# A change to a kernel

A Trainium2 kernel in Tile for eight cores. Each change is traced through the code before it is run; then its result is given, and at the end why.

## The inputs

From the reference program:

~~~python
D_MODEL = 1024
BATCH = 1
SEQ = 1024
DEPTH = 1
CHUNK = 64
MIX_WIDTH = D_MODEL
CONV_WIDTH = MIX_WIDTH // 2
CONV_KERNEL = 31
HGRN_WIDTH = MIX_WIDTH - CONV_WIDTH
HGRN_HEAD_DIM = 128
HGRN_HEADS = HGRN_WIDTH // HGRN_HEAD_DIM
IN_WIDTH = 2 * CONV_WIDTH + 4 * HGRN_WIDTH
D_FF = -(-8 * D_MODEL // (3 * 256)) * 256
N_MOD = 6
EPS = 1e-6
kernel_name = "hymba_conformer_hgrn2_adaln_block"
_drawn_inputs = setup_float32
def setup_float32(seed: int = 0) -> dict:
    key = jax.random.key(0)
    ks = jax.random.split(key, 20)
    nrm = lambda k, shape, s: jax.random.normal(k, shape, jnp.float32) * s
    gain = lambda k, shape: 1.0 + nrm(k, shape, 0.05)
    return {
        "x": nrm(ks[0], (BATCH, SEQ, D_MODEL), 1.0),
        "c": nrm(ks[1], (BATCH, D_MODEL), 1.0),
        "w_ada": nrm(ks[2], (DEPTH, D_MODEL, N_MOD * D_MODEL), D_MODEL ** -0.5),
        "b_ada": nrm(ks[3], (DEPTH, N_MOD * D_MODEL), 0.02),
        "g_pre_mix": gain(ks[4], (DEPTH, D_MODEL)),
        "g_post_mix": gain(ks[5], (DEPTH, D_MODEL)),
        "w_in": nrm(ks[6], (DEPTH, D_MODEL, IN_WIDTH), D_MODEL ** -0.5),
        "conv_w": nrm(ks[7], (DEPTH, CONV_KERNEL, CONV_WIDTH), CONV_KERNEL ** -0.5),
        "conv_b": nrm(ks[8], (DEPTH, CONV_WIDTH), 0.02),
        "conv_ln_g": gain(ks[9], (DEPTH, CONV_WIDTH)),
        "conv_ln_b": nrm(ks[10], (DEPTH, CONV_WIDTH), 0.02),
        "hgrn_lower_bounds": nrm(ks[11], (DEPTH, HGRN_WIDTH), 0.1),
        "hgrn_norm_g": gain(ks[12], (DEPTH, HGRN_HEAD_DIM)),
        "w_out": nrm(ks[13], (DEPTH, MIX_WIDTH, D_MODEL), MIX_WIDTH ** -0.5),
        "g_pre_ffn": gain(ks[14], (DEPTH, D_MODEL)),
        "g_post_ffn": gain(ks[15], (DEPTH, D_MODEL)),
        "w_ffn_in": nrm(ks[16], (DEPTH, D_MODEL, 2 * D_FF), D_MODEL ** -0.5),
        "w_ffn_out": nrm(ks[17], (DEPTH, D_FF, D_MODEL), D_FF ** -0.5),
    }
def setup_float32(seed=0):
    import zlib
    import numpy as np
    out = dict(_drawn_inputs(seed))
    spreads = {}
    factors = {'conv_b': 6.503, 'conv_ln_g': 2.985, 'conv_ln_b': 8.0, 'hgrn_norm_g': 3.073}
    for name, (base, spread) in spreads.items():
        noise = np.random.default_rng([zlib.crc32(name.encode()), seed]).standard_normal(out[name].shape)
        drawn = base * np.exp(spread * noise) if base else spread * noise
        out[name] = __import__('jax').numpy.asarray(drawn.astype(out[name].dtype))
    for name, factor in factors.items():
        out[name] = (out[name] * factor).astype(out[name].dtype)
    return out
def setup_inputs():
    return {k: jnp.asarray(v).astype(jnp.bfloat16) for k, v in setup_float32(0).items()}
~~~

## The kernel

This version passes the check below.

~~~python
import concourse.bass as bass
import concourse.tile as tile
from concourse import mybir
from concourse.libnrt import (
    TRN2_NUM_CORES_PER_NODE,
    PhysicalAddress,
    get_dma_mask_from_physical,
    logical_to_physical_core_id,
)
BF = mybir.dt.bfloat16
F32 = mybir.dt.float32
I16 = mybir.dt.int16
AF = mybir.ActivationFunctionType
OP = mybir.AluOpType
ALL = [list(range(8))]
EIGHT = ("core_a", "core_b", "hbm")
EPS = 1e-6
P = 128
NODE = TRN2_NUM_CORES_PER_NODE
HALF = 1408
GROUPS = ((0, 4), (4, 4), (8, 3))
def input_shard_spec():
    return {
        "c": (None, EIGHT),
        "w_ada": (None, EIGHT, None),
        "w_ffn_out": (None, "hbm", None),
    }
def phys_of(node_id_4):
    return [logical_to_physical_core_id(lg, node_id_4, trn_type="TRN2") for lg in range(NODE)]
def kernel(tc, ins, outs):
    nc = tc.nc
    x = ins["x"][0]
    out = outs[0]
    V, S, T, G, SY = nc.vector, nc.scalar, nc.tensor, nc.gpsimd, nc.sync
    w_in = ins["w_in"][0].rearrange("(k p) n -> p k n", p=P)
    w_out = ins["w_out"][0].rearrange("(k p) n -> p k n", p=P)
    w_fi = ins["w_ffn_in"][0].rearrange("(k p) n -> p k n", p=P)
    w_fo = ins["w_ffn_out"][0].rearrange("(k p) n -> p k n", p=P)
    same = phys_of(0) == phys_of(1)
    narms = NODE if same else 4 * NODE
    def dep(frm, to):
        tc.add_manual_dep(frm.ins, to.ins.name, mybir.DependencyInfo(mybir.DependencyClass.Sync, mybir.DependencyReason.DATA), reason="")
    ET = mybir.EngineType
    with (
        tc.manual_schedule(engines={ET.PE, ET.DVE, ET.Activation, ET.Pool, ET.SP}),
        tc.sbuf_pool(name="cst", bufs=1) as cst,
        tc.sbuf_pool(name="wt", bufs=9) as wt,
        tc.sbuf_pool(name="act", bufs=1) as act,
        tc.sbuf_pool(name="db", bufs=2) as db,
        tc.psum_pool(name="ps", bufs=8) as psp,
    ):
        def bank(shape, dt=F32, name="bank"):
            return psp.tile(shape, dt, name=name, tag="bank")
        hist = []
        small = []
        FLY = (4, 3)
        def psize(ap):
            n = 1
            for d in ap.shape:
                n *= d
            return max(1, round(2 * n / 262144))
        def load(dst, src, gate=None, fly=0):
            size = psize(dst)
            i = SY.dma_start(out=dst, in_=src)
            k, have = len(hist), 0
            while k > 0 and have < (fly or (FLY[0] if len(hist) < 12 else FLY[1])):
                k -= 1
                have += hist[k][1]
            if k > 0:
                dep(i, hist[k - 1][0])
            if gate is not None:
                dep(i, gate)
            hist.append((i, size))
            if small:
                small.pop(0)()
            return i
        def wtile(src, kk, n, name, gate=None, pieces=2):
            t = wt.tile([P, 8 * 512], BF, name=name, tag="w8")
            v = t[:, 0:kk * n].rearrange("p (k n) -> p k n", k=kk)
            st = (kk + pieces - 1) // pieces
            for a in range(0, kk, st):
                b = min(kk, a + st)
                load(v[:, a:b, :], src[:, a:b, :], gate)
                gate = None
            return v
        class Coll:
            def __init__(self, stream, outs_, n=1):
                self.cm = tc.collective(replica_groups=ALL, shared_outs=outs_, sems=n, stream=stream)
                self.cc = self.cm.__enter__()
            def gather(self, recv, send, pat):
                self.cc.remote_dma_broadcast_einops(recv[:], send[:], remote_sem=self.cc.sems[0], repeat=pat)
                self.cc.wait_inc(self.cc.sems[0], 16, acquire=[recv[:]])
                self.close()
            def close(self):
                self.cm.__exit__(None, None, None)
        mr1 = cst.tile([P, 8, 16], F32, name="mr1")
        mr2 = cst.tile([P, 8, 32], F32, name="mr2")
        br = cst.tile([32, P], F32, name="br")
        Sg = act.tile([P, 8, 512], BF, name="Sg", tag="Sg")
        hp = [act.tile([P, 4, P], BF, name=f"hp{i}") for i in range(2)]
        c_m1 = Coll("m1", [mr1[:]])
        wa = act.tile([P, 2048], BF, name="wa", tag="x2")
        ccol = cst.tile([P, 1], BF, name="ccol")
        mhalf = cst.tile([P, 4], F32, name="mhalf")
        V.memset(mhalf[:], -0.5)
        ce = cst.tile([P, 1], F32, name="ce")
        S.activation(ce[:], mhalf[:, 0:1], AF.Exp)
        S.dma_start(out=ccol[:], in_=ins["c"].rearrange("a (p f) -> p (a f)", f=1), allow_slow_non_contiguous=True)
        S.dma_start(out=wa[:, 0:1024], in_=ins["w_ada"][0][:, 0:1024])
        offs = {}
        def rows(names, t, eng):
            row = 0
            for nm in names:
                n = ins[nm].shape[1] // P
                go = lambda o=t[row:row + n, :], nm=nm: eng.dma_start(out=o, in_=ins[nm][0].rearrange("(r p) -> r p", p=P))
                go() if eng is S else small.append(go)
                offs[nm] = (t, row, n)
                row += n
        prmA = cst.tile([56, P], BF, name="prmA")
        rows(("b_ada", "g_pre_mix"), prmA, S)
        pid_s = SY.partition_id()
        xt = cst.tile([P, 1024], BF, name="xt")
        xh = act.tile([32, 1024], BF, name="xh", tag="res")
        cwr = cst.tile([32, 512], BF, name="cwr")
        V.memset(cwr[:], 0.0)
        SY.dma_start(out=xt[:], in_=x[bass.ds(pid_s * 128, 128), :])
        SY.dma_start(out=xh[:], in_=x[bass.ds(((pid_s + 7) % 8) * 128 + 96, 32), :])
        SY.dma_start(out=wa[:, 1024:2048], in_=ins["w_ada"][0][:, 1024:2048])
        w_f = wt.tile([P, 8, 512], BF, name="w_f", tag="w8")
        load(w_f[:, :, 0:256], w_in[:, :, 1536:1792])
        load(w_f[:, 0:4, 256:512], w_in[:, 0:4, 1792:2048])
        def win(c0, name, pc=1, fly=0):
            t = wt.tile([P, 8, 512], BF, name=name, tag="w8")
            for h in range(2):
                for k in range(0, 8, 8 // pc):
                    load(t[:, k:k + 8 // pc, h * 256:h * 256 + 256], w_in[:, k:k + 8 // pc, c0 + h * 256:c0 + h * 256 + 256], None, fly)
            return t
        prmB = cst.tile([33, P], BF, name="prmB")
        cbr = cst.tile([1, 512], BF, name="cbr")
        ones = cst.tile([P, 512], BF, name="ones")
        one1 = ones[:, 0:P]
        V.memset(one1, 1.0)
        onesf = cst.tile([P, P], F32, name="onesf")
        V.memset(onesf[:], 1.0)
        V.memset(ones[:, P:512], 1.0)
        sc = cst.tile([P, 1], BF, name="sc")
        def warm(n, rhs=None):
            pw = bank([P, 512], F32, "pw")
            for _ in range(n):
                T.matmul(pw[:], lhsT=one1, rhs=ones[:] if rhs is None else rhs, start=True, stop=True)
        pw0 = bank([P, P], F32, "pw")
        for _ in range(4):
            T.matmul(pw0[:], lhsT=one1, rhs=one1, start=True, stop=True)
        warm(10)
        identf = cst.tile([P, P], F32, name="identf")
        G.affine_select(out=identf[:], in_=onesf[:], pattern=[[-1, P]], compare_op=OP.is_equal, fill=0.0, base=0, channel_multiplier=1)
        ident = cst.tile([P, P], BF, name="ident")
        V.tensor_copy(out=ident[:], in_=identf[:])
        hd = cst.tile([32, 4], F32, name="hd")
        V.tensor_reduce(out=hd[:], in_=identf[0:32, 0:32].rearrange("p (a h) -> p h a", a=8), axis=mybir.AxisListType.X, op=OP.add)
        msel = cst.tile([32, 8, 4], F32, name="msel")
        G.affine_select(out=msel[:], in_=hd[:].unsqueeze(1).to_broadcast([32, 8, 4]), pattern=[[-4, 8], [0, 4]], compare_op=OP.is_ge, fill=0.0, base=-4, channel_multiplier=1)
        ptab = cst.tile([32, 8], F32, name="ptab")
        G.affine_select(out=ptab[:], in_=onesf[0:32, 0:8], pattern=[[4, 8]], compare_op=OP.is_gt, fill=0.0, base=0, channel_multiplier=-1)
        rtab = cst.tile([P, 8, 8], F32, name="rtab")
        G.affine_select(out=rtab[:], in_=onesf[:, 0:64].rearrange("p (a b) -> p a b", a=8), pattern=[[1, 8], [-1, 8]], compare_op=OP.is_gt, fill=0.0, base=0, channel_multiplier=0)
        G.dma_start(out=cwr[0:31, :], in_=ins["conv_w"][0])
        m32 = cst.tile([P, 32], BF, name="m32")
        with nc.allow_low_precision("0/1 mask"):
            V.tensor_reduce(out=m32[:], in_=identf[:].rearrange("p (r c) -> p c r", r=4), axis=mybir.AxisListType.X, op=OP.add)
        ST = act.tile([P, 4, P], BF, name="ST")
        V.memset(ST[:], 0.0)
        m16 = cst.tile([P, P], I16, name="m16")
        m8 = cst.tile([P, P], I16, name="m8")
        mB = cst.tile([P, P], I16, name="mB")
        def pair_mask(m, lv):
            v = m[:].rearrange("p (n e) -> p n e", e=2 * lv)
            n = 64 // lv
            G.memset(m[:], 0)
            G.memset(v[:, :, lv:2 * lv], 1)
            G.affine_select(out=v, in_=v, pattern=[[-2 * lv, n], [0, 2 * lv]], compare_op=OP.is_ge, fill=0.0, base=0, channel_multiplier=1)
            G.affine_select(out=v, in_=v, pattern=[[2 * lv, n], [0, 2 * lv]], compare_op=OP.is_ge, fill=0.0, base=lv - 1, channel_multiplier=-1)
        def base_mask(m):
            v = m[:].rearrange("p (n e) -> p n e", e=8)
            G.memset(m[:], 1)
            G.affine_select(out=v, in_=v, pattern=[[-8, 16], [0, 8]], compare_op=OP.is_ge, fill=0.0, base=0, channel_multiplier=1)
            G.affine_select(out=v, in_=v, pattern=[[8, 16], [1, 8]], compare_op=OP.is_ge, fill=0.0, base=0, channel_multiplier=-1)
        pair_mask(m16, 16)
        kL = {}
        qL = {}
        for lv in (64, 32, 16, 8):
            kL[lv] = act.tile([P, 4, P], BF, name=f"k{lv}")
            qL[lv] = act.tile([P, 4, P], BF, name=f"q{lv}")
        for lv in (16, 8):
            G.memset(kL[lv][:], 0.0)
            G.memset(qL[lv][:], 0.0)
        rsv = {}
        def rstd_rows(ssq, n, scale, name, np_=P):
            v = cst.tile([P, n], F32, name=name + "_v")
            V.tensor_scalar(v[0:np_, :], ssq, scale, EPS, OP.mult, OP.add)
            r = cst.tile([P, n], F32, name=name + "_r")
            G.tensor_tensor(r[0:np_, :], v[0:np_, :], mhalf[0:np_, 0:n], OP.pow)
            rsv[name] = v
            return r[0:np_, :]
        S.activation(ce[:], ccol[:], AF.Exp, scale=-1.0)
        spw = cst.tile([P, 1], F32, name="spw")
        S.activation(spw[:], mhalf[:, 0:1], AF.Softplus)
        cr = cst.tile([P, 1], F32, name="cr")
        V.tensor_scalar(cr[:], ce[:], 1.0, None, OP.add)
        cr2 = cst.tile([P, 1], F32, name="cr2")
        V.reciprocal(cr2[:], cr[:])
        V.tensor_tensor(sc[:], ccol[:], cr2[:], OP.mult)
        pid_v = V.partition_id()
        msel2 = cst.tile([32, 32], F32, name="msel2")
        V.tensor_scalar(msel2[:], msel[:].rearrange("p a b -> p (a b)"), ptab[:, bass.ds(pid_v, 1)], None, OP.mult)
        rsel = cst.tile([P, 8], F32, name="rsel")
        V.tensor_copy(out=rsel[:], in_=rtab[:].rearrange("p a b -> p (a b)")[:, bass.ds(pid_v * 8, 8)])
        junkh = act.tile([32, 1024], BF, name="junkh", tag="hh")
        ssh = cst.tile([32, 1], F32, name="ssh")
        V.scalar_tensor_tensor(junkh[:], xh[:], 1.0, xh[:], OP.mult, OP.mult, accum_out=ssh[:])
        junk = act.tile([P, 1024], BF, name="junk", tag="junk")
        ssx = cst.tile([P, 1], F32, name="ssx")
        S.activation(junk[:], xt[:], AF.Square, accum_out=ssx[:])
        rx = rstd_rows(ssx[:], 1, 1.0 / 1024, "rx")
        prmT = {}
        def pcol(nm):
            t, o, n = offs[nm]
            return prmT[t.name][:, o:o + n]
        def ptrans(t, n, name):
            r = cst.tile([P, n], F32, name=name)
            pp = bank([P, n], BF, "pp")
            T.transpose(pp[:], t[:], ident[0:n, 0:n])
            prmT[t.name] = r
            return pp, r
        def pcopy(pp, r):
            return V.tensor_copy(out=r[:], in_=pp[:])
        modc = cst.tile([P, 48], F32, name="modc")
        def mod_mm(w, n):
            pm = bank([P, n], F32, "pm")
            for j in range(n):
                T.matmul(pm[:, j:j + 1], lhsT=w[:, j * P:(j + 1) * P], rhs=sc[:], start=True, stop=True)
            return pm
        def mod_send(pm, n, coll, recv):
            send = cst.tile([P, n], F32, name=f"ms{n}")
            V.tensor_copy(out=send[:], in_=pm[:])
            coll.gather(recv, send, "R p f -> S p R f")
        def mod_recv(recv, j0, n):
            mt = cst.tile([P, n], F32, name=f"mt{n}")
            V.tensor_reduce(out=mt[:], in_=recv[:].rearrange("p r j -> p j r"), axis=mybir.AxisListType.X, op=OP.add)
            V.tensor_tensor(modc[:, j0:j0 + n], mt[:], pcol("b_ada")[:, j0:j0 + n], OP.add)
        pm_1 = mod_mm(wa, 16)
        mod_send(pm_1, 16, c_m1, mr1)
        gz = cst.tile([P, 4], F32, name="gz")
        gate1 = V.memset(gz[:], 0.0)
        ppA = ptrans(prmA, 56, "prmAT")
        pcopy(*ppA)
        rh = rstd_rows(ssh[:], 1, 1.0 / 1024, "rh", 32)
        cwT = cst.tile([P, 4, 32], BF, name="cwT")
        pcw = bank([P, 4, 32], BF, "pcw")
        for b in range(4):
            T.transpose(pcw[:, b, :], cwr[:, b * P:(b + 1) * P], ident[0:32, 0:32])
        S.activation(cwT[:], pcw[:], AF.Copy, scale=0.5)
        wU = cst.tile([P, 4, 4, 8], BF, name="wU")
        warm(2)
        pwu = [bank([P, 4, 8], F32, "pwu") for _ in range(4)]
        for r in range(4):
            for q in range(4):
                T.matmul(pwu[r][32 * q:32 * q + 32, :, :], lhsT=ident[32 * r:32 * r + 32, 32 * r:32 * r + 32], rhs=cwT[32 * r:32 * r + 32, :, q:32:4], start=True, stop=True)
        for r in range(4):
            S.activation(wU[:, r, :, :], pwu[r][:], AF.Copy)
        dgu = [cst.tile([P, 4, 8, 32], BF, name=f"dgu{b}") for b in range(4)]
        def diag(b, eng):
            eng.tensor_tensor(dgu[b][:], wU[:, :, b, :].unsqueeze(3).to_broadcast([P, 4, 8, 32]), m32[:].unsqueeze(1).unsqueeze(1).to_broadcast([P, 4, 8, 32]), OP.mult)
        for b in range(3):
            diag(b, G)
        load(w_f[:, 4:8, 256:512], w_in[:, 4:8, 1792:2048], gate1)
        warm(2)
        small.append(lambda: SY.dma_start(out=cbr[:], in_=ins["conv_b"][:, :]))
        rows(("conv_ln_g", "conv_ln_b", "hgrn_norm_g", "g_post_mix", "g_pre_ffn", "g_post_ffn"), prmB, SY)
        w_g = win(512, "w_g")
        w_i = wtile(w_in[:, :, 2048:2560], 8, 512, "w_i")
        w_v = win(0, "w_v")
        w_q = win(1024, "w_q", 2, 5)
        wa2 = wtile(ins["w_ada"][0][:, 2048:6144].rearrange("p (k n) -> p k n", k=2), 2, 2048, "wa2")
        w_og = win(2560, "w_og", 2)
        w_o0 = wtile(w_out[:, :, 0:512], 8, 512, "w_o0", None, 4)
        w_o1 = wtile(w_out[:, :, 512:1024], 8, 512, "w_o1", None, 4)
        rxv = rsv["rx"]
        c_be = Coll("bend", [br[:]])
        xn = act.tile([P, 1024], BF, name="xn", tag="xn")
        V.tensor_scalar(xn[:], xt[:], rx, None, OP.mult)
        xhn = act.tile([32, 1024], BF, name="xhn", tag="ef")
        S.activation(xhn[:], xh[:], AF.Copy, scale=rh)
        mod_recv(mr1, 0, 16)
        A1 = cst.tile([P, 8], F32, name="A1")
        V.scalar_tensor_tensor(A1[:], modc[:, 8:16], 1.0, pcol("g_pre_mix"), OP.add, OP.mult)
        sh1 = modc[:, 0:8]
        px = [bank([P, 4, P], BF, "px") for _ in range(2)]
        for k in range(4):
            for i in (1, 0):
                T.transpose(px[i][:, k, :], xn[:, (4 * i + k) * P:(4 * i + k + 1) * P], ident[:])
        ph = bank([P, 8, 32], BF, "ph")
        for k in range(8):
            T.transpose(ph[:, k, :], xhn[:, k * P:(k + 1) * P], ident[0:32, 0:32])
        hTs = [act.tile([P, 4, 160], BF, name=f"hT{i}", tag=f"hT{i}") for i in range(2)]
        def hTk(k):
            return hTs[k // 4][:, k % 4, :]
        KORD = (4, 5, 0, 6, 1, 7, 2, 3)
        KOR2 = (0, 4, 1, 5, 2, 6, 3, 7)
        for k in KORD:
            if k < 4:
                V.tensor_scalar(hTk(k)[:, 32:160], px[0][:, k, :], A1[:, k:k + 1], sh1[:, k:k + 1], OP.mult, OP.add)
            else:
                S.activation(hTk(k)[:, 32:160], px[1][:, k - 4, :], AF.Identity, bias=sh1[:, k:k + 1], scale=A1[:, k:k + 1])
        hh = act.tile([P, 8, 32], F32, name="hh", tag="hh")
        V.tensor_tensor(hh[:], ph[:], A1[:].unsqueeze(2).to_broadcast([P, 8, 32]), OP.mult)
        for i in (1, 0):
            V.tensor_tensor(hTs[i][:, :, 0:32], hh[:, 4 * i:4 * i + 4, :], sh1[:, 4 * i:4 * i + 4].unsqueeze(2).to_broadcast([P, 4, 32]), OP.add)
        def zT(w, name, z=None, bs_=range(4)):
            z = bank([P, 4, P], F32, name) if z is None else z
            for b in bs_:
                for i, k in enumerate(KORD):
                    T.matmul(z[:, b, :], lhsT=w[:, k, b * P:(b + 1) * P], rhs=hTk(k)[:, 32:160], start=(i == 0), stop=(i == 7))
            return z
        def D(shape, name, tag="D"):
            return db.tile(shape, F32, name=name, tag=tag)
        zf = bank([P, 4, P], F32, "zf")
        for i, k in enumerate(KORD):
            for b in range(4):
                T.matmul(zf[:, b, :], lhsT=w_f[:, k, b * P:(b + 1) * P], rhs=hTk(k)[:, 32:160], start=(i == 0 and b == 0), stop=(i == 7 and b == 3))
        srst = cst.tile([P, 4, P], BF, name="srst")
        V.memset(srst[:], 1.0)
        V.memset(srst[:, :, 0:1], 0.0)
        u = act.tile([P, 4, 162], BF, name="u")
        V.memset(u[:, :, 160:162], 0.0)
        zc = act.tile([P, 512], F32, name="zc", tag="zc")
        V.tensor_scalar(zc[:], zf[:].rearrange("p h t -> p (h t)"), -20.0, None, OP.max)
        L = act.tile([P, 512], F32, name="L", tag="L")
        S.activation(L[:], zc[:], AF.Softplus, scale=-1.0)
        ce2 = cst.tile([P, 1], F32, name="ce2")
        S.activation(ce2[:], L[:, 0:1], AF.Exp)
        nb = act.tile([P, 4, P], F32, name="nb", tag="nb")
        zk = act.tile([P, 512], F32, name="zk", tag="junk")
        G.tensor_tensor(zk[:], zc[:], L[:], OP.add)
        V.tensor_tensor_scan(nb[:].rearrange("p h t -> p (h t)"), srst[:].rearrange("p h t -> p (h t)"), L[:], 0.0, OP.mult, OP.add)
        nbe = cst.tile([P, 4], F32, name="nbe")
        V.tensor_copy(out=nbe[:], in_=nb[:, :, 127])
        De = D([P, 4, P], "De")
        V.tensor_tensor(De[:], nb[:], nb[:, :, 127:128].to_broadcast([P, 4, P]), OP.subtract)
        kT = act.tile([P, 4, P], BF, name="kT")
        S.activation(kT[:].rearrange("p h t -> p (h t)"), zk[:], AF.Exp, scale=-1.0)
        Ee = db.tile([P, 4, P], BF, name="Ee", tag="E")
        S.activation(Ee[:], De[:], AF.Exp)
        EL = {}
        def level(lv, eng, tag):
            nbl = 64 // lv
            Dl = D([P, 4 * nbl, 2, lv], "Dl" + tag, tag)
            v4 = nb[:].rearrange("p h (b e s) -> p (h b) e s", e=2, s=lv)
            ref = v4[:, :, 0, lv - 1:lv].to_broadcast([P, 4 * nbl, lv])
            eng.tensor_tensor(Dl[:, :, 0, :], v4[:, :, 0, :], ref, OP.subtract)
            eng.tensor_tensor(Dl[:, :, 1, :], ref, v4[:, :, 1, :], OP.subtract)
            EL[lv] = Dl
        def level_exp(lv):
            E = act.tile([P, 4, P], BF, name=f"E{lv}")
            S.activation(E[:].rearrange("p h t -> p (h t)"), EL[lv][:].rearrange("p a b c -> p (a b c)"), AF.Exp)
            EL[lv] = E
        def half_of(t, lv, e):
            return t[:].rearrange("p h (b e s) -> p (h b) e s", e=2, s=lv)[:, :, e, :]
        def klev(lv, eng):
            eng.tensor_tensor(half_of(kL[lv], lv, 0), half_of(kT, lv, 0), half_of(EL[lv], lv, 0), OP.mult)
        level(64, V, "D")
        kt = act.tile([P, 4, P], BF, name="kt")
        V.tensor_tensor(kt[:], kT[:], Ee[:], OP.mult)
        level(16, G, "DP")
        level(8, G, "DP")
        DB = act.tile([P, 64, 8], F32, name="DB", tag="ddG")
        nbB = nb[:].rearrange("p h (b s) -> p (h b) s", s=8)
        G.tensor_tensor(DB[:], nbB, nbB[:, :, 3:4].to_broadcast([P, 64, 8]), OP.subtract)
        zg = [bank([P, 2, 160], F32, "zg") for _ in range(2)]
        for pr_ in range(2):
            for k in KORD:
                for b in (2 * pr_, 2 * pr_ + 1):
                    T.matmul(zg[pr_][:, b % 2, :], lhsT=w_g[:, k, b * P:(b + 1) * P], rhs=hTk(k), start=(k == KORD[0] and b % 2 == 0), stop=(k == KORD[7] and b % 2 == 1))
        tg = []
        for i in range(2):
            t = db.tile([P, 2, 160], F32, name="tg", tag="cg")
            S.activation(t[:], zg[i][:], AF.Tanh, scale=0.5)
            tg.append(t)
        pe_ = bank([4, P], F32, "pe_")
        T.matmul(pe_[:], lhsT=nbe[:], rhs=identf[:], start=True, stop=True)
        bs = cst.tile([4, P], F32, name="bs")
        V.tensor_copy(out=bs[:], in_=pe_[:])
        zi = bank([P, 512], F32, "zi")
        for k in range(8):
            T.matmul(zi[:], lhsT=hTk(k)[:, 32:160], rhs=w_i[:, k, :], start=(k == 0), stop=(k == 7))
        c_be.gather(br, bs, "R h k -> S (R h) k")
        c_st = Coll("st", [Sg[:]])
        level_exp(64)
        level(32, V, "D")
        level_exp(16)
        vt = act.tile([P, 512], BF, name="vt")
        S.activation(vt[:], zi[:], AF.Copy)
        level_exp(8)
        level_exp(32)
        Eq = act.tile([P, 4, P], BF, name="Eq")
        S.activation(Eq[:], nb[:], AF.Exp, scale=-1.0)
        EBk = db.tile([P, 4, P], BF, name="EBk", tag="E")
        S.activation(EBk[:].rearrange("p h t -> p (h t)"), DB[:].rearrange("p a b -> p (a b)"), AF.Exp)
        EBq = act.tile([P, 4, P], BF, name="EBq")
        S.activation(EBq[:].rearrange("p h t -> p (h t)"), DB[:].rearrange("p a b -> p (a b)"), AF.Exp, scale=-1.0)
        pkt = bank([P, 4, P], BF, "pkt")
        for h in range(4):
            T.transpose(pkt[:, h, :], kt[:, h, :], ident[:])
        ktok = act.tile([P, 4, P], BF, name="ktok")
        V.tensor_copy(out=ktok[:], in_=pkt[:])
        zv = [bank([P, 2, 160], F32, "zv") for _ in range(2)]
        def zv_block(b):
            for k in KORD:
                T.matmul(zv[b // 2][:, b % 2, :], lhsT=w_v[:, k, b * P:(b + 1) * P], rhs=hTk(k), start=(k == KORD[0]), stop=(k == KORD[7]))
        zv_block(0)
        pS = bank([P, 512], F32, "pS")
        for h in range(4):
            T.matmul(pS[:, h * P:(h + 1) * P], lhsT=ktok[:, h, :], rhs=vt[:, h * P:(h + 1) * P], start=True, stop=True)
        Ss = act.tile([P, 512], BF, name="Ss")
        V.tensor_copy(out=Ss[:], in_=pS[:])
        diag(3, G)
        c_st.gather(Sg, Ss, "R p f -> S p R f")
        c_m2 = Coll("m2", [mr2[:]])
        pair_mask(m8, 8)
        base_mask(mB)
        for b in (1, 2, 3):
            zv_block(b)
        pC = bank([P, 32], F32, "pC")
        T.matmul(pC[:], lhsT=br[:], rhs=msel2[:], start=True, stop=True)
        C0 = cst.tile([P, 32], F32, name="C0")
        S.activation(C0[:], pC[:], AF.Exp, scale=-1.0)
        S.activation(spw[:], ssx[:], AF.Silu)
        for lv in (64, 16, 32, 8):
            klev(lv, V)
        hsel = rsel[:, 0:1]
        for i in range(2):
            V.scalar_tensor_tensor(u[:, 2 * i:2 * i + 2, 0:160], tg[i][:], 1.0, zv[i][:], OP.add, OP.mult)
            V.tensor_scalar(u[:, 2 * i:2 * i + 2, 0:32], u[:, 2 * i:2 * i + 2, 0:32], hsel, None, OP.mult)
        C = cst.tile([P, 8, 4], F32, name="C")
        UA = [act.tile([P, 2, 2, 156], BF, name=f"UA{i}") for i in range(2)]
        UD = [act.tile([P, 2, 2, 156], BF, name=f"UD{i}") for i in range(2)]
        def shift(i):
            pus = []
            for r in range(4):
                pus.append(bank([P, 2, 156], F32, "pus"))
            for e in range(2):
                for r in range(4):
                    for q in range(4):
                        T.matmul(pus[r][32 * q:32 * q + 32, e, :], lhsT=ident[32 * r:32 * r + 32, 32 * r:32 * r + 32], rhs=u[32 * r:32 * r + 32, 2 * i + e, 2 + q:158 + q], start=True, stop=True)
            return pus
        def shift_evac(i, pus, eng):
            for r in range(2):
                if eng is S:
                    S.activation(UA[i][:, r, :, :], pus[r][:], AF.Copy)
                else:
                    V.tensor_copy(out=UD[i][:, r, :, :], in_=pus[2 + r][:])
        pu0 = shift(0)
        shift_evac(0, pu0, V)
        shift_evac(0, pu0, S)
        V.tensor_tensor(C[:], C0[:].rearrange("p (a b) -> p a b", a=8), rsel[:].unsqueeze(2).to_broadcast([P, 8, 4]), OP.mult)
        zq = zT(w_q, "zq", None, (0, 1))
        pu1 = shift(1)
        shift_evac(1, pu1, V)
        shift_evac(1, pu1, S)
        ppB = ptrans(prmB, 33, "prmBT")
        pcopy(*ppB)
        kB = act.tile([P, 4, P], BF, name="kB")
        V.tensor_tensor(kB[:], kT[:], EBk[:], OP.mult)
        py = bank([P, 4, P], F32, "py")
        def conv(b):
            T.matmul(py[:, b, :], lhsT=cbr[:, b * P:(b + 1) * P], rhs=ones[0:1, 0:P], start=True, stop=False)
            for j in range(8):
                for r in range(4):
                    src = UA[b // 2][:, r, b % 2, :] if r < 2 else UD[b // 2][:, r - 2, b % 2, :]
                    T.matmul(py[32 * r:32 * r + 32, b, :], lhsT=dgu[b][:, r, j, :], rhs=src[:, 4 * j:4 * j + 128], start=False, stop=(j == 7))
        zT(w_q, "zq", zq, (2, 3))
        conv(0)
        conv(1)
        conv(2)
        conv(3)
        SgP = act.tile([P, 7, 2, P], BF, name="SgP", tag="x2")
        SgD = act.tile([P, 7, P], BF, name="SgD", tag="xn")
        SgA = act.tile([P, 7, P], BF, name="SgA", tag="junk")
        def sgp(h):
            G.tensor_tensor(SgP[:, :, h, :], Sg[:, 0:7, (2 + h) * P:(3 + h) * P], C[:, 0:7, 2 + h:3 + h].to_broadcast([P, 7, P]), OP.mult)
        def sga(rs):
            for r in rs:
                S.activation(SgA[:, r, :], Sg[:, r, P:2 * P], AF.Copy, scale=C[:, r, 1:2])
        def Sgr(r, h):
            return SgD[:, r, :] if h == 0 else SgA[:, r, :] if h == 1 else SgP[:, r, h - 2, :]
        sgp(0)
        sgp(1)
        qT = act.tile([P, 4, P], BF, name="qT")
        S.activation(qT[:], zq[:], AF.Silu)
        sga(range(4))
        def qmul(lv):
            V.tensor_tensor(half_of(qL[lv], lv, 1), half_of(qT, lv, 1), half_of(EL[lv], lv, 1), OP.mult)
        for lv in (64, 32, 16, 8):
            qmul(lv)
        qB = act.tile([P, 4, P], BF, name="qB")
        V.tensor_tensor(qB[:], qT[:], EBq[:], OP.mult)
        qt = act.tile([P, 4, P], BF, name="qt")
        V.tensor_tensor(qt[:], qT[:], Eq[:], OP.mult)
        for r in range(7):
            V.tensor_scalar(SgD[:, r, :], Sg[:, r, 0:P], C[:, r, 0:1], None, OP.mult)
        yb = act.tile([P, 4, P], BF, name="yb", tag="yb")
        S.activation(yb[:], py[:], AF.Copy)
        sga(range(4, 7))
        mu = act.tile([P, P], BF, name="mu")
        yc = act.tile([P, 4, P], BF, name="yc")
        y2 = act.tile([P, 4, P], BF, name="y2", tag="y2")
        def ln_sums():
            pmu = bank([P, P], F32, "pmu")
            for b in range(4):
                T.matmul(pmu[:], lhsT=one1, rhs=yb[:, b, :], start=(b == 0), stop=(b == 3))
            V.tensor_scalar(mu[:], pmu[:], 1.0 / 512, None, OP.mult)
            V.tensor_tensor(yc[:], yb[:], mu[:].unsqueeze(1).to_broadcast([P, 4, P]), OP.subtract)
            V.tensor_tensor(y2[:], yc[:], yc[:], OP.mult)
        def ln_var():
            pv = bank([P, 1], F32, "pv")
            for b in range(4):
                T.matmul(pv[:], lhsT=y2[:, b, :], rhs=one1[:, 0:1], start=(b == 0), stop=(b == 3))
            return rstd_rows(pv[:], 1, 1.0 / 512, "rv")
        def row_diag(g_post, gate0, name):
            col = cst.tile([P, 8], F32, name=name + "c")
            V.tensor_tensor(col[:], modc[:, gate0:gate0 + 8], pcol(g_post), OP.mult)
            dd = act.tile([P, 8, P], BF, name="dd" + name, tag="ddG")
            G.affine_select(out=dd[:], in_=col[:].unsqueeze(2).to_broadcast([P, 8, P]), pattern=[[0, 8], [-1, P]], compare_op=OP.is_equal, fill=0.0, base=0, channel_multiplier=1)
            return dd
        def row_mm(dd):
            pb2 = [bank([P, 512], F32, "pb") for _ in range(2)]
            for hf in range(2):
                T.matmul(pb2[hf][:], lhsT=one1, rhs=dd[:, 4 * hf:4 * hf + 4, :].rearrange("p a b -> p (a b)"), start=True, stop=True)
            return pb2
        def row_bcast(dd, name):
            r = cst.tile([P, 1024], BF, name=name, tag=name)
            for hf in range(2):
                pb = bank([P, 512], F32, "pb")
                T.matmul(pb[:], lhsT=one1, rhs=dd[:, 4 * hf:4 * hf + 4, :].rearrange("p a b -> p (a b)"), start=True, stop=True)
                S.activation(r[:, hf * 512:hf * 512 + 512], pb[:], AF.Copy)
            return r
        def score(kk, qq):
            psB = bank([P, 4, P], F32, "psB")
            for h in range(4):
                T.matmul(psB[:, h, :], lhsT=kk[:, h, :], rhs=qq[:, h, :], start=True, stop=True)
            return psB
        def pred(m, psB):
            V.copy_predicated(ST[:], m[:].unsqueeze(1).to_broadcast([P, 4, P]), psB[:])
        psx16 = score(kL[16], qL[16])
        psx8 = score(kL[8], qL[8])
        ln_sums()
        psA = bank([P, 4, P], F32, "psA")
        for h in range(4):
            T.matmul(psA[0:64, h, 64:128], lhsT=kL[64][:, h, 0:64], rhs=qL[64][:, h, 64:128], start=True, stop=True)
            for b in range(2):
                o = 64 * b
                T.matmul(psA[o:o + 32, h, o + 32:o + 64], lhsT=kL[32][:, h, o:o + 32], rhs=qL[32][:, h, o + 32:o + 64], start=True, stop=True)
        S.activation(ST[0:64, :, 64:128], psA[0:64, :, 64:128], AF.Copy)
        S.activation(ST[0:32, :, 32:64], psA[0:32, :, 32:64], AF.Copy)
        S.activation(ST[64:96, :, 96:128], psA[64:96, :, 96:128], AF.Copy)
        psxB = score(kB, qB)
        rv = ln_var()
        pm_2 = mod_mm(wa2.rearrange("p k n -> p (k n)"), 32)
        pred(m16, psx16)
        mod_send(pm_2, 32, c_m2, mr2)
        c_h2 = Coll("h2", [hp[i][:] for i in range(2)], 2)
        ddv = act.tile([P, P], F32, name="ddv", tag="dd")
        V.tensor_scalar(ddv[:], identf[:], rv[:, 0:1], None, OP.mult)
        zo = bank([P, 4, P], F32, "zo")
        def zo_blocks(bs_):
            for b in bs_:
                for i, k in enumerate(KORD):
                    T.matmul(zo[:, b, :], lhsT=w_og[:, k, b * P:(b + 1) * P], rhs=hTk(k)[:, 32:160], start=(i == 0), stop=(i == 7))
        zo_blocks((0, 1))
        pr = bank([P, P], F32, "pr")
        T.matmul(pr[:], lhsT=onesf[:], rhs=ddv[:], start=True, stop=True)
        pred(m8, psx8)
        yn = act.tile([P, 4, P], F32, name="yn", tag="ef")
        V.tensor_tensor(yn[:], yc[:], pr[:].unsqueeze(1).to_broadcast([P, 4, P]), OP.mult)
        mixA = act.tile([P, 4, P], BF, name="mixA")
        mixB = act.tile([P, 4, P], BF, name="mixB")
        lg, lb = pcol("conv_ln_g"), pcol("conv_ln_b")
        for b in range(4):
            S.activation(mixA[:, b, :], yn[:, b, :], AF.Silu, scale=lg[:, b:b + 1], bias=lb[:, b:b + 1])
        pred(mB, psxB)
        po = bank([P, 4, P], F32, "po")
        for h in (0, 2, 1, 3):
            for r in range(7):
                T.matmul(po[:, h, :], lhsT=Sgr(r, h), rhs=qt[:, h, :], start=(r == 0 and h == 0), stop=False)
        for h in range(4):
            T.matmul(po[:, h, :], lhsT=vt[:, h * P:(h + 1) * P], rhs=ST[:, h, :], start=False, stop=(h == 3))
        mod_recv(mr2, 16, 32)
        ddG1 = row_diag("g_post_mix", 16, "G1")
        A2 = cst.tile([P, 8], F32, name="A2")
        V.scalar_tensor_tensor(A2[:], modc[:, 32:40], 1.0, pcol("g_pre_ffn"), OP.add, OP.mult)
        sh2 = modc[:, 24:32]
        osq = act.tile([P, 4, P], BF, name="osq")
        S.activation(osq[:], po[:], AF.Square)
        PIECES = ((0, 512), (512, 256), (768, 256))
        pm = [bank([P, n], F32, f"pm{i}") for i, (_, n) in enumerate(PIECES)]
        def wo_mm(i, ks):
            c0, n = PIECES[i]
            w = (w_o0, w_o1, w_o1)[i]
            for k in ks:
                mx = mixA if k < 4 else mixB
                T.matmul(pm[i][:], lhsT=mx[:, k % 4, :], rhs=w[:, k, c0 % 512:c0 % 512 + n], start=(k == 0), stop=(k == 7))
        zo_blocks((2, 3))
        pos = bank([P, 4], F32, "pos")
        for h in range(4):
            T.matmul(pos[:, h:h + 1], lhsT=osq[:, h, :], rhs=one1[:, 0:1], start=True, stop=True)
        ro = rstd_rows(pos[:], 4, 1.0 / 128, "ro")
        sg = act.tile([P, 4, P], F32, name="sg", tag="zc")
        S.activation(sg[:], zo[:], AF.Silu)
        G1 = row_bcast(ddG1, "G1")
        S.activation(spw[:], ssx[:], AF.Sqrt)
        ng = pcol("hgrn_norm_g")
        og = act.tile([P, 4, P], F32, name="og", tag="L")
        V.scalar_tensor_tensor(og[:], po[:], ng, sg[:], OP.mult, OP.mult)
        ddo = act.tile([P, 4, P], BF, name="ddo", tag="dd")
        for i in range(4):
            V.tensor_scalar(ddo[:, i, :], ident[:], ro[:, i:i + 1], None, OP.mult)
        wo_mm(0, range(4))
        wo_mm(1, range(4))
        pro = [bank([P, 2, P], F32, "pro") for _ in range(2)]
        for i in range(2):
            T.matmul(pro[i][:], lhsT=one1, rhs=ddo[:, 2 * i:2 * i + 2, :], start=True, stop=True)
            V.tensor_tensor(mixB[:, 2 * i:2 * i + 2, :], og[:, 2 * i:2 * i + 2, :], pro[i][:], OP.mult)
        wo_mm(2, range(4))
        ddG2 = row_diag("g_post_ffn", 40, "G2")
        def accum(acc, ss, i, scale, first, name):
            v = cst.tile([P, 1], F32, name=f"{name}{i}")
            if acc is None and first is None:
                V.tensor_scalar(v[:], ss[:, i:i + 1], scale, None, OP.mult)
            else:
                V.tensor_scalar(v[:], ss[:, i:i + 1], scale, first if acc is None else acc[:], OP.mult, OP.add)
            return v
        def rsqrt(ss, acc, name):
            d = cst.tile([P, 1], F32, name=name + "d")
            S.activation(d[:], ss, AF.Sqrt, scale=1.0 / 1024, bias=acc[:])
            r = cst.tile([P, 1], F32, name=name)
            V.reciprocal(r[:], d[:])
            return r[:]
        ss2 = cst.tile([P, 3], F32, name="ss2")
        sy = cst.tile([P, 3], F32, name="sy")
        sxy = cst.tile([P, 3], F32, name="sxy")
        junkd = act.tile([P, 512], BF, name="junkd", tag="y2")
        junk = act.tile([P, 1024], BF, name="junk_", tag="junk")
        x2 = act.tile([P, 1024], F32, name="x2", tag="x2")
        psl = [slice(c0, c0 + n) for c0, n in PIECES]
        def gated(i):
            V.tensor_tensor(x2[:, psl[i]], pm[i][:], G1[:, psl[i]], OP.mult)
        def cross(i):
            V.scalar_tensor_tensor(junkd[:, 0:PIECES[i][1]], x2[:, psl[i]], 2.0, xt[:, psl[i]], OP.mult, OP.mult, accum_out=sxy[:, i:i + 1])
        def sqy(i):
            S.activation(junk[:, psl[i]], x2[:, psl[i]], AF.Square, accum_out=sy[:, i:i + 1])
        def sqm(i):
            S.activation(junk[:, psl[i]], pm[i][:], AF.Square, accum_out=ss2[:, i:i + 1])
        wo_mm(0, range(4, 8))
        sqm(0)
        gated(0)
        am = accum(None, ss2, 0, 1.0 / 1024, EPS, "am")
        wo_mm(1, range(4, 8))
        sqy(0)
        sqm(1)
        cross(0)
        am = accum(am, ss2, 1, 1.0 / 1024, EPS, "am")
        gated(1)
        wo_mm(2, range(4, 8))
        sqm(2)
        rmd = cst.tile([P, 1], F32, name="rmd")
        S.activation(rmd[:], ss2[:, 2:3], AF.Sqrt, scale=1.0 / 1024, bias=am[:])
        gated(2)
        sqy(1)
        sqy(2)
        rmt = cst.tile([P, 1], F32, name="rm")
        V.reciprocal(rmt[:], rmd[:])
        rm = rmt[:]
        cross(1)
        cross(2)
        warm(6)
        pb2 = row_mm(ddG2)
        def resid(i, eng):
            eng.scalar_tensor_tensor(x2[:, psl[i]], x2[:, psl[i]], rm, xt[:, psl[i]], OP.mult, OP.add)
        cxy = cst.tile([P, 1], F32, name="cxy")
        V.tensor_reduce(out=cxy[:], in_=sxy[:], axis=mybir.AxisListType.X, op=OP.add)
        cyy = cst.tile([P, 1], F32, name="cyy")
        V.tensor_reduce(out=cyy[:], in_=sy[:], axis=mybir.AxisListType.X, op=OP.add)
        c1 = cst.tile([P, 1], F32, name="c1")
        V.scalar_tensor_tensor(c1[:], cyy[:], rm, cxy[:], OP.mult, OP.add)
        c2 = cst.tile([P, 1], F32, name="c2")
        V.scalar_tensor_tensor(c2[:], c1[:], rm, ssx[:], OP.mult, OP.add)
        resid(0, V)
        resid(1, V)
        resid(2, V)
        epsc = cst.tile([P, 1], F32, name="epsc")
        G.memset(epsc[:], EPS)
        r2 = rsqrt(c2[:], epsc, "r2")
        warm(5, junk[:, 0:512])
        h2 = [act.tile([P, 512], BF, name=f"h2{i}", tag=("ef", "yb")[i]) for i in range(2)]
        ph2 = [bank([P, 4, P], BF, "ph2") for _ in range(2)]
        h2T = [act.tile([P, 4, P], BF, name=f"h2T{i}") for i in range(2)]
        for q in range(2):
            S.activation(h2[1][:, 256 * q:256 * q + 256], x2[:, 512 + 256 * q:768 + 256 * q], AF.Copy, scale=r2)
            V.tensor_scalar(h2[0][:, 256 * q:256 * q + 256], x2[:, 256 * q:256 * q + 256], r2, None, OP.mult)
        for q in range(2):
            for hf, k in ((0, 2 * q), (0, 2 * q + 1), (1, 2 * q), (1, 2 * q + 1)):
                T.transpose(ph2[hf][:, k, :], h2[hf][:, k * P:(k + 1) * P], ident[:])
        for k in KOR2:
            if k < 4:
                V.tensor_scalar(h2T[0][:, k, :], ph2[0][:, k, :], A2[:, k:k + 1], sh2[:, k:k + 1], OP.mult, OP.add)
            else:
                S.activation(h2T[1][:, k - 4, :], ph2[1][:, k - 4, :], AF.Identity, bias=sh2[:, k:k + 1], scale=A2[:, k:k + 1])
        S.activation(spw[:], ssx[:], AF.Silu)
        G2 = cst.tile([P, 1024], BF, name="G2")
        for hf in range(2):
            S.activation(G2[:, hf * 512:hf * 512 + 512], pb2[hf][:], AF.Copy)
        def p2p(coll, pieces, to_of, wait_on):
            cc = coll.cc
            for arm in tc.SwitchCoreId([mybir.EngineType.Pool], n=narms):
                rank = arm.logical % 8
                base = arm.logical - rank
                tab = phys_of(arm.node_id_4 & 1)
                def ph_(r):
                    return tab[(base + r) % NODE]
                ps, pd = arm.pa.phys, ph_(to_of(rank))
                pa = PhysicalAddress.from_phys(pd)
                tot = sum(bin(get_dma_mask_from_physical(ph_(r), ph_(rank))).count("1") for r in range(8) if to_of(r) == rank)
                for i, (o, dst_of, src_ap) in enumerate(pieces):
                    cc.remote_dma(dst_of(rank), src_ap, remote_sem=cc.sems[i], pid=pa.pnc, routing_id=pa.rid, dma_engine_mask=get_dma_mask_from_physical(ps, pd))
                if rank in wait_on:
                    for i, (o, _, _) in enumerate(pieces):
                        cc.wait_inc(cc.sems[i], tot, acquire=[o])
            coll.close()
        PAIR = list(range(8))
        p2p(c_h2, [(hp[i][:], (lambda r, i=i: hp[i][:]), h2T[i][:]) for i in range(2)], lambda r: r ^ 1, PAIR)
        yrecv = act.tile([P, 1024], BF, name="yrecv", tag="L")
        c_yx = Coll("yx", [yrecv[:]])
        off = (pid_s % 2) * HALF
        wgs, wus, wos = [], [], []
        for b0, n in GROUPS:
            wgs.append(wtile(w_fi[:, :, bass.ds(off + b0 * P, n * P)], 8, n * P, "wg", None, 4))
            wus.append(wtile(w_fi[:, :, bass.ds(off + (2816 + b0 * P), n * P)], 8, n * P, "wu", None, 4))
        for b0, n in GROUPS:
            wos.append(wtile(w_fo[:, b0:b0 + n, :], n, 1024, "wo"))
        def ffn_in(rhs, name):
            hid = act.tile([P, 11, P], BF, name=name, tag="Sg" if name == "hid_p" else "hido")
            for g, (b0, n) in enumerate(GROUPS):
                pg = bank([P, 4, P], F32, "pg")
                pu = bank([P, 4, P], F32, "pu")
                for pz, w in ((pg, wgs[g]), (pu, wus[g])):
                    if g == 0 and pz is pg and name == "hid_o":
                        for i, k in enumerate(KOR2):
                            for b in range(n):
                                T.matmul(pz[:, b, :], lhsT=w[:, k, b * P:(b + 1) * P], rhs=rhs[k // 4][:, k % 4, :], start=(i == 0 and b == 0), stop=(i == 7 and b == n - 1))
                        continue
                    for b in range(n):
                        for i, k in enumerate(KORD):
                            T.matmul(pz[:, b, :], lhsT=w[:, k, b * P:(b + 1) * P], rhs=rhs[k // 4][:, k % 4, :], start=(i == 0), stop=(i == 7))
                sgt = db.tile([P, 4, P], F32, name="sgt", tag="D")
                S.activation(sgt[:, 0:n, :], pg[:, 0:n, :], AF.Silu)
                V.tensor_tensor(hid[:, b0:b0 + n, :], sgt[:, 0:n, :], pu[:, 0:n, :], OP.mult)
            return hid
        def ffn_out(hid, yy, c0, n, extra=None):
            for b in range(11):
                g, bb = b // 4, b % 4
                T.matmul(yy[:], lhsT=hid[:, b, :], rhs=wos[g][:, bb, c0:c0 + n], start=(b == 0), stop=(b == 10 and extra is None))
            if extra is not None:
                T.matmul(yy[:], lhsT=ident[:], rhs=extra, start=False, stop=True)
        fin = [cst.tile([P, 3 + i, 1024], BF, name=f"fin{i}", tag=f"dg{i}") for i in range(2)]
        hid_o = ffn_in(h2T, "hid_o")
        hid_p = ffn_in(hp, "hid_p")
        S.activation(spw[:], ssx[:], AF.Sqrt)
        yp = [bank([P, 512], F32, "yp") for _ in range(2)]
        ysend = act.tile([P, 1024], BF, name="ysend", tag="xn")
        ffn_out(hid_p, yp[0], 0, 512)
        V.tensor_copy(out=ysend[:, 0:512], in_=yp[0][:])
        ffn_out(hid_p, yp[1], 512, 512)
        V.tensor_copy(out=ysend[:, 512:1024], in_=yp[1][:])
        p2p(c_yx, [(yrecv[:], lambda r: yrecv[:], ysend[:])], lambda r: r ^ 1, PAIR)
        c_fin = Coll("fin", [f[:] for f in fin], 4)
        yo = [bank([P, n], F32, "yo") for _, n in PIECES]
        ss4 = cst.tile([P, 3], F32, name="ss4")
        ysum = act.tile([P, 1024], F32, name="ysum", tag="dd")
        res = act.tile([P, 1024], BF, name="res", tag="res")
        aq = None
        for i, (c0, n) in enumerate(PIECES):
            sl = slice(c0, c0 + n)
            ffn_out(hid_o, yo[i], c0, n, yrecv[:, sl])
            S.activation(junk[:, sl], yo[i][:], AF.Square, accum_out=ss4[:, i:i + 1])
            if i < 2:
                aq = accum(aq, ss4, i, 1.0 / 1024, EPS, "aq")
            else:
                ry = rsqrt(ss4[:, 2:3], aq, "ry")
            V.tensor_tensor(ysum[:, sl], yo[i][:], G2[:, sl], OP.mult)
        for hf in range(2):
            sl = slice(hf * 512, hf * 512 + 512)
            V.scalar_tensor_tensor(res[:, sl], ysum[:, sl], ry, x2[:, sl], OP.mult, OP.add)
        cc = c_fin.cc
        for arm in tc.SwitchCoreId([mybir.EngineType.Pool], n=narms):
            rank = arm.logical % 8
            base = arm.logical - rank
            tab = phys_of(arm.node_id_4 & 1)
            pd = tab[base % NODE]
            pa = PhysicalAddress.from_phys(pd)
            g = 0 if rank < 4 else 1
            if rank > 0:
                for i in range(2):
                    sl = slice(i * 512, i * 512 + 512)
                    cc.remote_dma(fin[g][:, rank - (1, 4)[g], sl], res[:, sl], remote_sem=cc.sems[2 * g + i], pid=pa.pnc, routing_id=pa.rid, dma_engine_mask=get_dma_mask_from_physical(arm.pa.phys, pd))
            else:
                cc.wait_entry_barrier(synchronizes=[fin[0][:], fin[1][:]])
                for q in range(2):
                    tot = sum(bin(get_dma_mask_from_physical(tab[(base + r) % NODE], pd)).count("1") for r in ((1, 2, 3), (4, 5, 6, 7))[q])
                    for i in range(2):
                        cc.wait_inc(cc.sems[2 * q + i], tot, acquire=[fin[q][:, :, i * 512:i * 512 + 512]])
        c_fin.close()
        ov = out[0].rearrange("(r p) f -> p r f", p=P)
        pid = nc.partition_id()
        with tc.If(pid == 0):
            for i in range(2):
                sl = slice(i * 512, i * 512 + 512)
                SY.dma_start(out=ov[:, 0, sl], in_=res[:, sl])
            for i in range(2):
                sl = slice(i * 512, i * 512 + 512)
                for q in range(2):
                    o, n = ((1, 3), (4, 4))[q]
                    SY.dma_start(out=ov[:, o:o + n, sl], in_=fin[q][:, :, sl])
~~~

## The check

Each version is built for the chip and then run in the instruction-level simulator with its race detector on. The run must end, and the outputs must be finite and agree with the reference within bounds. A version can fail by a data race, a semaphore race, a deadlock, NaN or inf, wrong values, a read of memory that it has not written, or a refusal by the build. The simulator fills memory that was never written with NaN and refuses most reads of bytes that still belong to an earlier tile. Tile gives a tile its slot at its first write; tiles of one tag take their slots in the order in which the code first writes them, while other ready work may be reordered; a deadlock over slots is found when the kernel is built. The race detector takes semaphore waits and drains, with what follows from them, as order. Queue order serves between TensorE's matmuls and transposes, except in the row-tile case below; on another engine it does not order a compute instruction's write after an earlier compute instruction's read, whatever the distance. It also counts as data races, when nothing orders them, two engines on one PSUM bank and 32-partition quadrant, reads included; two matmuls from different row tiles of one tiling mode into one bank and quadrant; and two Pool instructions in which different Q7 cores both read or both write the same 16 partitions, the cores being counted from each operand's start partition. A wait on an engine's compute instruction covers its earlier compute instructions. Most reads of SBUF or PSUM bytes last written under another tensor's name are refused, padding included.

## Change 1, to the kernel above

~~~diff
--- before.py
+++ after.py
@@ -652,53 +652,51 @@
         junk = act.tile([P, 1024], BF, name="junk_", tag="junk")
         x2 = act.tile([P, 1024], F32, name="x2", tag="x2")
         psl = [slice(c0, c0 + n) for c0, n in PIECES]
+        yg = act.tile([P, 1024], F32, name="yg", tag="Sg")
         def gated(i):
-            V.tensor_tensor(x2[:, psl[i]], pm[i][:], G1[:, psl[i]], OP.mult)
-        def cross(i):
-            V.scalar_tensor_tensor(junkd[:, 0:PIECES[i][1]], x2[:, psl[i]], 2.0, xt[:, psl[i]], OP.mult, OP.mult, accum_out=sxy[:, i:i + 1])
+            V.tensor_tensor(yg[:, psl[i]], pm[i][:], G1[:, psl[i]], OP.mult)
+        def cross(i, eng):
+            eng.scalar_tensor_tensor(junkd[:, 0:PIECES[i][1]], yg[:, psl[i]], 2.0, xt[:, psl[i]], OP.mult, OP.mult, accum_out=sxy[:, i:i + 1])
         def sqy(i):
-            S.activation(junk[:, psl[i]], x2[:, psl[i]], AF.Square, accum_out=sy[:, i:i + 1])
+            S.activation(junk[:, psl[i]], yg[:, psl[i]], AF.Square, accum_out=sy[:, i:i + 1])
         def sqm(i):
             S.activation(junk[:, psl[i]], pm[i][:], AF.Square, accum_out=ss2[:, i:i + 1])
-        wo_mm(0, range(4, 8))
-        sqm(0)
+        def resid(i, eng):
+            eng.scalar_tensor_tensor(x2[:, psl[i]], yg[:, psl[i]], rm, xt[:, psl[i]], OP.mult, OP.add)
+        epsc = cst.tile([P, 1], F32, name="epsc")
+        G.memset(epsc[:], EPS)
+        for i in range(3):
+            wo_mm(i, range(4, 8))
+            sqm(i)
+        am = None
         gated(0)
-        am = accum(None, ss2, 0, 1.0 / 1024, EPS, "am")
-        wo_mm(1, range(4, 8))
-        sqy(0)
-        sqm(1)
-        cross(0)
-        am = accum(am, ss2, 1, 1.0 / 1024, EPS, "am")
+        for i in range(2):
+            am = accum(am, ss2, i, 1.0 / 1024, EPS, "am")
         gated(1)
-        wo_mm(2, range(4, 8))
-        sqm(2)
         rmd = cst.tile([P, 1], F32, name="rmd")
         S.activation(rmd[:], ss2[:, 2:3], AF.Sqrt, scale=1.0 / 1024, bias=am[:])
-        gated(2)
-        sqy(1)
-        sqy(2)
+        for i in range(3):
+            if i == 2:
+                gated(2)
+            sqy(i)
         rmt = cst.tile([P, 1], F32, name="rm")
         V.reciprocal(rmt[:], rmd[:])
         rm = rmt[:]
-        cross(1)
-        cross(2)
+        for i in range(3):
+            cross(i, G if i == 0 else V)
+        resid(2, G)
+        resid(1, G)
         warm(6)
         pb2 = row_mm(ddG2)
-        def resid(i, eng):
-            eng.scalar_tensor_tensor(x2[:, psl[i]], x2[:, psl[i]], rm, xt[:, psl[i]], OP.mult, OP.add)
+        cyy = cst.tile([P, 1], F32, name="cyy")
+        V.tensor_reduce(out=cyy[:], in_=sy[:], axis=mybir.AxisListType.X, op=OP.add)
         cxy = cst.tile([P, 1], F32, name="cxy")
         V.tensor_reduce(out=cxy[:], in_=sxy[:], axis=mybir.AxisListType.X, op=OP.add)
-        cyy = cst.tile([P, 1], F32, name="cyy")
-        V.tensor_reduce(out=cyy[:], in_=sy[:], axis=mybir.AxisListType.X, op=OP.add)
         c1 = cst.tile([P, 1], F32, name="c1")
         V.scalar_tensor_tensor(c1[:], cyy[:], rm, cxy[:], OP.mult, OP.add)
         c2 = cst.tile([P, 1], F32, name="c2")
         V.scalar_tensor_tensor(c2[:], c1[:], rm, ssx[:], OP.mult, OP.add)
         resid(0, V)
-        resid(1, V)
-        resid(2, V)
-        epsc = cst.tile([P, 1], F32, name="epsc")
-        G.memset(epsc[:], EPS)
         r2 = rsqrt(c2[:], epsc, "r2")
         warm(5, junk[:, 0:512])
         h2 = [act.tile([P, 512], BF, name=f"h2{i}", tag=("ef", "yb")[i]) for i in range(2)]
~~~

### Trace

1. The diff, hunk by hunk.
 - New tile `yg`, `[P, 1024]` F32, pool `act`, tag "Sg".
 - `gated` writes `yg` instead of `x2`; `cross` and `sqy` read `yg`, and `cross` takes an engine.
 - `resid` moves up, reads `yg` and writes `x2`; `epsc` and its Pool memset move up.
 - The `wo_mm`/`sqm` pairs become one loop; `am`, `gated`, `sqy` are reordered. Banks pm[0..2], columns of `ss2`, `sy`.
 - `cross(0)` goes to Pool, 1 and 2 stay on Vector; `resid(2)` and `resid(1)` go to Pool, `resid(0)` stays on Vector.
 - `cyy` is reduced before `cxy`.

2. Tag "Sg", one slot. Its users in order of first write are `Sg` (8×512×2 = 8192 bytes), `yg` (1024×4 = 4096) and `hid_p` (11×128×2 = 2816). The slot stays at 8192 bytes, so no space is added. Does anything read `Sg` after `gated(0)` in code order? Its readers are `sgp(0)`, `sgp(1)`, both `sga` calls and the loop `SgD[:, r, :]`, all written before the scores. They feed `po`, hence `osq`, `mixB` and `wo_mm(0, range(4, 8))`, all before `gated(0)` can have its input. No reader of `Sg` depends on `yg`, so the release cannot form a circle.

3. Could a peer still write into `Sg` while `yg` holds the slot? `gather` ends in `wait_inc(self.cc.sems[0], 16, acquire=[recv[:]])`. The readers of `Sg` follow that acquire, and the slot passes on only after them. The full count of 16 means that all the data has landed, as the Trainium skill states on its DMA page. Late arrival is excluded.

4. `yg` against `hid_p`. `yg` is last read by `cross(0..2)`, `sqy(0..2)` and `resid(0..2)`. `hid_p` is first written in `ffn_in(hp, "hid_p")`, whose input `hp` comes from `h2T`, which comes from all of `x2`. On one core `hp` comes from the peer, so its arrival does not order the local reads of `yg`; the slot release does. The local `resid` calls wait for nothing from `hid_p`. No cycle arises.

5. Who writes `yg` before each read? `PIECES` gives columns 0:512, 512:768, 768:1024. `gated(0)`, `gated(1)`, `gated(2)` write exactly those. `sqy(0)` and `sqy(1)` come after their `gated`; at i = 2 the loop calls `gated(2)` and then `sqy(2)`. All `cross` and `resid` calls come later. No read precedes its write.

6. `x2`, tag "x2": previous holders are `wa` and `SgP`. Its first write is now `resid(2, G)`, after the `po` matmuls that read `SgP`. `resid(2)`, `resid(1)`, `resid(0)` write 768:1024, 512:768, 0:512, which covers all 1024 columns. `h2[1]` reads 512:1024, the Pool part, and `h2[0]` reads 0:512. Those cross-engine reads are dependencies of tracked tiles and get semaphores. The last reader, `res`, comes much later.

7. `am`. Trip i = 0: acc is None and first = EPS, so `v = ss2[0]/1024 + EPS`. Trip i = 1: `ss2[1]/1024 + am0`. `rmd` then takes sqrt(ss2[2]/1024 + am1). This is the old arithmetic. `rm` is bound before any call to `resid`, so the closure finds it.

8. PSUM. Each of pm[0..2] is its own bank. `sqm(i)` on ScalarE and `gated(i)` on VectorE read one bank; could they collide? They carry a same-bank dependency within one tile, so they are serialized, and `wo_mm` precedes both. TensorE issues three groups, each in its own bank; half-open groups existed before through `range(4)`. Order of bank tiles stays `pm0..2`, `pro`, `pw`, `pb`, `pb`, `pw`, `ph2`, `ph2`. The pm banks are freed by `sqm` and `gated`, which wait, through `mixB`, for the two `pro` banks and on none of the other later ones.

9. `junk` on ScalarE: the `sqm` writes and then the `sqy` writes to the same slices, with `warm(5, junk[:, 0:512])` reading 0:512 afterwards. Both bytes and name are defined by then, and the write pairs are tracked on the tile.

10. `junkd`, tag "y2": `cross(0, G)` writes 0:512, `cross(1, V)` and `cross(2, V)` write 0:256. Is this an unordered write pair over two engines? The overlap is on one tile, so the Vector write gets a wait on the Pool instruction. `sxy` columns 0, 1, 2 are disjoint; `cxy` reads all three and waits for both engines. The old tile `y2` was read by `ln_var` matmuls far earlier, and the release covers the Pool write.

11. Legality on Pool. `cross(0)` reads `yg` and `xt`, both SBUF, and writes `junkd` and `sxy`, both SBUF; `resid` reads `yg`, `rm`, `xt` and writes `x2`, all SBUF. No PSUM operand appears; the skill forbids GpSimd those. All operands start at partition 0 over 128 partitions, so core k serves the same 16 partitions in every one, and no two cores share partitions. Does Pool take this fused operation with an accumulator output? The Trainium skill does not say; neither do the printed lines, so this stays as open risk. Operation types mult/mult and mult/add are ordinary fp32 ones.

12. Pool's neighbours: `ddG2`'s affine_select, the `epsc` memset, `cross(0)`, `resid(2)`, `resid(1)`, then the `c_h2` sends. The sends need `h2T`, which needs `x2`, so the new work adds time and no circular wait. `epsc` is written before `rsqrt` reads it.

13. Values. `c1 = cyy*rm + cxy` and `c2 = c1*rm + ssx` still expand the sum of (yg·rm + xt)². `cxy` carries the factor 2.0 as before. Swapping the two reductions changes nothing.

14. Weighing. Slots, data order, banks and arithmetic all close. The riskiest new access is `cross(0, G)` sharing `junkd` with Vector; it closes by the tracked overlap on one tile. The remaining doubt is whether the build takes the accumulator output on Pool. The forecast is a pass, with a refusal by the build as the chief alternative.

Verdict before the run: it passes the check (chance of passing: 71 in 100).

### Result

The version was refused by the build.

~~~text
ValueError: I-1168: Engine Pool is invalid for TensorScalarPtr instruction. Must be DVE. A scalar_tensor_tensor runs only on the Vector engine (DVE), and the compiler refuses the program. Use nc.vector.scalar_tensor_tensor
~~~

## Trying a fix

The message refuses a TensorScalarPtr instruction on engine Pool: a `scalar_tensor_tensor` runs only on DVE. Three calls of the change issue one on Pool: `cross(i, G if i == 0 else V)` at i = 0, `resid(2, G)` and `resid(1, G)`. The message names no line; the first is likely the one met. The limit concerns the operation itself, so `resid` fails even without an accumulator output. A repair must give Pool only operations that it takes. `resid` splits into `G.tensor_tensor` with `rm` broadcast and a second one that adds `xt`, the form that `sgp` already uses. `cross(0)` needs `accum_out`, which a `tensor_tensor` here does not supply, and a later reduction would return a pass to another engine. That line goes back to Vector.

~~~diff
--- before.py
+++ after.py
@@ -663,5 +663,9 @@
             S.activation(junk[:, psl[i]], pm[i][:], AF.Square, accum_out=ss2[:, i:i + 1])
         def resid(i, eng):
-            eng.scalar_tensor_tensor(x2[:, psl[i]], yg[:, psl[i]], rm, xt[:, psl[i]], OP.mult, OP.add)
+            if eng is G:
+                G.tensor_tensor(x2[:, psl[i]], yg[:, psl[i]], rm.to_broadcast([P, PIECES[i][1]]), OP.mult)
+                G.tensor_tensor(x2[:, psl[i]], x2[:, psl[i]], xt[:, psl[i]], OP.add)
+            else:
+                eng.scalar_tensor_tensor(x2[:, psl[i]], yg[:, psl[i]], rm, xt[:, psl[i]], OP.mult, OP.add)
         epsc = cst.tile([P, 1], F32, name="epsc")
         G.memset(epsc[:], EPS)
@@ -684,5 +688,5 @@
         rm = rmt[:]
         for i in range(3):
-            cross(i, G if i == 0 else V)
+            cross(i, V)
         resid(2, G)
         resid(1, G)
~~~

No `scalar_tensor_tensor` remains on Pool, and the two `tensor_tensor` calls compute the same yg·rm + xt in fp32. Both start at partition 0 over 128 partitions, so each core reads back only its own partitions of `x2`, and the tracked dependency orders the pair. No tile is added. The risks are the two-dimensional broadcast of `rm` and a slot or ordering fault in the moved `yg` code that the refusal hid. Both look small. Chance of passing: 88 in 100.

The patched version passed the check.

The run confirms that the build takes the broadcast `rm` and both Pool `tensor_tensor` calls, and that the check passes; the patched version was not run on a chip. The patch cures the fault for the check. It gives up the Pool share of `cross(0)`; a Pool product summed by a ScalarE activation with `accum_out` is another possible mend. No run tested either hunk alone, nor `tensor_scalar` on Pool.

## Why change 1 failed

The rule that decides the case comes from the build's message: the fused scalar-and-tensor operation exists on one engine, wherever its operands lie. In the kernel before the change, `resid` had an `eng` parameter too, but all its calls passed `V`, and `cross` was written with `V`. Pool's arithmetic there was `G.tensor_tensor` and `affine_select`.

On a chip. The build refuses this version, so no program exists and nothing reaches a chip.

The trace in hindsight. Step 11 went wrong. It asked "Does Pool take this fused operation with an accumulator output?", left that "as open risk", and then called the mult/mult and mult/add operations ordinary. It tested memories and partitions, and confined its doubt to the accumulator, though `resid(2, G)` and `resid(1, G)` have none. The printed code gave a hint, not proof: every earlier `scalar_tensor_tensor` is issued on `V`, while Pool's two-input work uses `G.tensor_tensor`. Step 14 kept a refusal by the build as the chief alternative, but it tied that doubt to the accumulator output alone and forecast a pass.

Step 8's bank order is also wrong: by first write, `pm2` comes after the two `pro` banks. Nothing turned on it. Step 3 rests the count of 16 on the DMA page's rule for a single DMA, whereas in this gather each of the eight senders adds 2; its conclusion stands. The slot and write-order reasoning on `yg` in steps 2 to 5 agrees with the pass of the patched version, which keeps `yg` under tag "Sg".

To carry over. When a change moves an instruction to another engine through an engine parameter, check each call for whether that engine has the instruction at all, apart from operand memory and accumulator: `scalar_tensor_tensor` is accepted on the Vector engine only.
